# A change to a kernel

A Trainium2 kernel in raw Bass. Each change is traced through the code before it is run; then its result is given, and at the end why.

## The inputs

From the reference program:

~~~python
D_MODEL = 1024
BATCH = 1
SEQ = 2048
DEPTH = 1
DEC_BATCH = 1
DEC_SEQ = 64
PAST_LEN = 512
CHUNK = 64
N_MIXERS = 4
EPS = 1e-6
HG_HEADS = 8
HG_DK = 128
HG_DV = D_MODEL // HG_HEADS
RET_HEADS = 4
RET_DK = D_MODEL // RET_HEADS
RET_DV = 2 * D_MODEL // RET_HEADS
ROPE_BASE = 10000.0
CONV_WIDTH = 3
FOX_HEADS = 16
FOX_DH = D_MODEL // FOX_HEADS
FOX_BIAS_INIT = 2.0
Q_BLOCK = 128
D_FF = ((8 * D_MODEL + 3 * 256 - 1) // (3 * 256)) * 256
kernel_name = 'hybrid_streaming_encoder_step'
F32 = jnp.float32
_drawn_inputs = setup_inputs
def setup_inputs(seed: int = 0) -> dict:
    key = jax.random.key(seed)
    ks = jax.random.split(key, 32)
    D = D_MODEL
    def nrm(k, shape, scale):
        return scale * jax.random.normal(k, shape, F32)
    hg_in = 2 * HG_HEADS * HG_DK + 2 * HG_HEADS * HG_DV
    ret_in = 2 * RET_HEADS * RET_DK + 2 * RET_HEADS * RET_DV
    return {
        'x_prompt': nrm(ks[0], (BATCH, SEQ, D), 1.0),
        'x_sample': nrm(ks[1], (DEC_BATCH, DEC_SEQ, D), 1.0),
        'state_hgrn': nrm(ks[2], (DEC_BATCH, HG_HEADS, HG_DK, HG_DV), 0.5),
        'state_ret': nrm(ks[3], (DEC_BATCH, RET_HEADS, RET_DK, RET_DV), 0.3),
        'state_conv': nrm(ks[4], (DEC_BATCH, CONV_WIDTH - 1, D), 1.0),
        'cache_fox_k': nrm(ks[5], (DEC_BATCH, PAST_LEN, FOX_HEADS, FOX_DH), 1.0),
        'cache_fox_v': nrm(ks[6], (DEC_BATCH, PAST_LEN, FOX_HEADS, FOX_DH), 1.0),
        'cache_fox_logf': jax.nn.log_sigmoid(FOX_BIAS_INIT + nrm(ks[7], (DEC_BATCH, PAST_LEN, FOX_HEADS), 1.0)),
        'norm_mix': 1.0 + nrm(ks[8], (DEPTH, D), 0.02),
        'norm_ffn': 1.0 + nrm(ks[9], (DEPTH, D), 0.02),
        'hg_w_in': nrm(ks[10], (D, hg_in), D ** -0.5),
        'hg_lower_bounds': nrm(ks[11], (DEPTH + 1, HG_HEADS * HG_DK), 0.1),
        'hg_out_gain': 1.0 + nrm(ks[12], (HG_DV,), 0.02),
        'hg_w_out': nrm(ks[13], (HG_HEADS * HG_DV, D), (HG_HEADS * HG_DV) ** -0.5),
        'ret_w_in': nrm(ks[14], (D, ret_in), D ** -0.5),
        'ret_gn_gain': 1.0 + nrm(ks[15], (RET_HEADS * RET_DV,), 0.02),
        'ret_w_out': nrm(ks[16], (RET_HEADS * RET_DV, D), (RET_HEADS * RET_DV) ** -0.5),
        'conv_w_in': nrm(ks[17], (D, 3 * D), D ** -0.5),
        'conv_w': nrm(ks[18], (CONV_WIDTH, D), CONV_WIDTH ** -0.5),
        'conv_w_out': nrm(ks[19], (D, D), D ** -0.5),
        'fox_w_in': nrm(ks[20], (D, 3 * D + FOX_HEADS), D ** -0.5),
        'fox_b_f': FOX_BIAS_INIT + nrm(ks[21], (FOX_HEADS,), 0.1),
        'fox_q_gain': 1.0 + nrm(ks[22], (FOX_DH,), 0.02),
        'fox_k_gain': 1.0 + nrm(ks[23], (FOX_DH,), 0.02),
        'fox_w_out': nrm(ks[24], (D, D), D ** -0.5),
        'ffn_w_gu': nrm(ks[25], (DEPTH, D, 2 * D_FF), D ** -0.5),
        'ffn_w_down': nrm(ks[26], (DEPTH, D_FF, D), D_FF ** -0.5),
    }
def setup_inputs(seed=0):
    import zlib
    import numpy as np
    out = dict(_drawn_inputs(seed))
    spreads = {}
    factors = {'norm_ffn': 4.343, 'hg_out_gain': 5.404}
    for name, (base, spread) in spreads.items():
        noise = np.random.default_rng([zlib.crc32(name.encode()), seed]).standard_normal(out[name].shape)
        drawn = base * np.exp(spread * noise) if base else spread * noise
        out[name] = __import__('jax').numpy.asarray(drawn.astype(out[name].dtype))
    for name, factor in factors.items():
        out[name] = (out[name] * factor).astype(out[name].dtype)
    return out
~~~

## The kernel

This version passes the check below. Parts that the changes do not touch are left out, as marked.

~~~python
import concourse.bass as bass
from concourse import mybir
F32 = mybir.dt.float32
F32R = mybir.dt.float32r
U32 = mybir.dt.uint32
ALU = mybir.AluOpType
ACT = mybir.ActivationFunctionType
P = 128
EPS = 1e-6
D = 1024
KT = D // P
HEADS = 8
CH = 64
SEQ, DEC = 2048, 64
BLOCKS = 4
TB = SEQ // BLOCKS
T0 = TB + DEC
FF = 2816
FT = FF // P
KP = 4
RING = 4
P_HEAD, P_OUT, P_GU, P_DN = 8, 2, 4, 6
OUT0 = HEADS * P_HEAD
GU0 = OUT0 + KT * P_OUT
DN0 = GU0 + FT * P_GU
PIECES = DN0 + KT * P_DN
LEAD = RING - 1
PAIRS = TB // P
def hybrid_layer(nc, x_t, w_all, gain_mix, gain_ffn, bounds, out_gain, state_in, y_t, state_p, state_s,
# ... lines 30 to 40 left out
    h_hi, _ = place("h_hi", [P, KT, T0], F32R)
    h_lo, _ = place("h_lo", [P, KT, T0], F32R)
    xres, _ = place("xres", [P, KT, T0])
# ... lines 44 to 54 left out
    xrstd, _ = place("xrstd", [P, T0])
    ebuf, _ = place("ebuf", [P, 2, T0])
    fbuf, _ = place("fbuf", [P, 2, T0])
    gmix, _ = place("gmix", [P, KT])
    gffn, _ = place("gffn", [P, KT])
# ... lines 60 to 69 left out
    a_hi, a_mid = place("a_hi", [P, FT, T0], F32R)
    a_lo, a_end = place("a_lo", [P, FT, T0], F32R)
    assert at[0] <= nc.sbuf_usable_end, (at[0], nc.sbuf_usable_end)
    over = [[a_at + HEADS * T0 * 4, a_mid], [a_mid + HEADS * T0 * 4, a_end]]
    def mixer(name, shape):
        for o in over:
            t, end = None, o[0]
            size = 4
            for n in shape[1:]:
                size *= n
            if o[0] + size <= o[1]:
                t, o[0] = place(name, shape, F32, offset=o[0])
                return t
        raise ValueError(name)
# ... lines 84 to 95 left out
    kf = mixer("kf", [P, T0])
    ke = mixer("ke", [P, T0])
    qe = mixer("qe", [P, T0])
    v_t = mixer("v_t", [P, T0])
    v_tok = mixer("v_tok", [P, PAIRS + 1, P])
    osq = mixer("osq", [P, T0])
    orstd = mixer("orstd", [P, T0])
    oscale = mixer("oscale", [P, T0])
    y32 = mixer("y32", [P, T0])
    ssum = mixer("ssum", [P, P])
    f_norm = mixer("f_norm", [P, T0])
    g_norm = mixer("g_norm", [P, T0])
    q_scale = mixer("q_scale", [P, T0])
    e_mid = mixer("e_mid", [P, 2 * PAIRS + 1])
    coef = mixer("coef", [P, 2 * PAIRS])
    ps = [nc.alloc_psum_tensor(f"ps{s}", [P, 2, 512], F32) for s in range(2)]
    ps_o = nc.alloc_psum_tensor("ps_o", [P, 512], F32)
    ps_s = nc.alloc_psum_tensor("ps_s", [P, 512], F32)
    ps_k = nc.alloc_psum_tensor("ps_k", [P, 512], F32)
    ps_u = nc.alloc_psum_tensor("ps_u", [P, 512], F32)
    sem = nc.alloc_semaphore
    x_first = [sem(f"x_first{m}") for m in range(KT)]
    smp_loaded, const_loaded, gains_loaded = sem("smp_loaded"), sem("const_loaded"), sem("gains_loaded")
    x_loaded = [sem("x_loaded_even"), sem("x_loaded_odd")]
    y_stored = [sem("y_stored_even"), sem("y_stored_odd")]
    w_loaded = [sem(f"w_loaded{r}") for r in range(RING)]
    w_hi_ready, w_lo_ready, pieces_done = sem("w_hi_ready"), sem("w_lo_ready"), sem("pieces_done")
# ... lines 123 to 127 left out
    f_norm_ready, g_norm_ready, q_scale_ready = sem("f_norm_ready"), sem("g_norm_ready"), sem("q_scale_ready")
# ... lines 129 to 131 left out
    ke_ready, qe_ready, coef_ready = sem("ke_ready"), sem("qe_ready"), sem("coef_ready")
    v_t_ready, v_turned, v_tok_ready = sem("v_t_ready"), sem("v_turned"), sem("v_tok_ready")
    vs_turned, vs_tok_ready = sem("vs_turned"), sem("vs_tok_ready")
# ... lines 135 to 137 left out
    ssum_ready = sem("ssum_ready")
    smid_ready = sem("smid_ready")
    osq_ready, oms_done, oln_ready, orstd_ready = sem("osq_ready"), sem("oms_done"), sem("oln_ready"), sem("orstd_ready")
    oscale_ready, y32_ready, y_hi_ready, y_lo_ready = sem("oscale_ready"), sem("y32_ready"), sem("y_hi_ready"), sem("y_lo_ready")
    x1_ready, y_added = sem("x1_ready"), sem("y_added")
    gate_norm_ready, silu_ready, silu_scaled, a32_ready = sem("gate_norm_ready"), sem("silu_ready"), sem("silu_scaled"), sem("a32_ready")
# ... lines 144 to 146 left out
    zeros_ready, zeros_stored, carried_stored = sem("zeros_ready"), sem("zeros_stored"), sem("carried_stored")
    def first(b):
        return isinstance(b, int)
    def pairs_of(b):
        return PAIRS + 1 if first(b) else PAIRS
    def pair_no(b, h, p):
        return (PAIRS + 1) * h + p if first(b) else HEADS + HEADS * PAIRS * b + PAIRS * h + p
    def sum_no(b, h, c):
        return (2 * PAIRS + 1) * h + c if first(b) else HEADS + 2 * PAIRS * HEADS * b + 2 * PAIRS * h + c
    def state_no(b, h, i):
        return (2 * PAIRS + 3) * h + i if first(b) else 2 * HEADS + (2 * PAIRS + 1) * (HEADS * b + h) + i
    def wait(eng, s, value):
        if not (isinstance(value, int) and value <= 0):
# ... lines 160 to 167 stand in the diff
        @block.tensor
        def _(pe):
            def norm_sum(b, T, nth):
                pe.wait_ge(ssq_ready, (KT + 1) * (nth + 1))
                for bank, c, n in halves(T):
                    mm = pe.matmul((ps_o if bank == 0 else ps_k)[:, 0:n], ones[:], ssq[:, c:c + n], start=True, stop=True)
                mm.then_inc(xms_ready, 1)
# ... lines 175 to 181 stand in the diff
                if first(b):
                    wait(pe, oln_ready, h)
# ... lines 184 to 212 left out
            def outputs(b, h, p):
                pe.wait_ge(sc_ready, pair_no(b, h, p) + 1)
                if p < PAIRS:
# ... lines 216 to 219 left out
                    pe.matmul(o, v_tok[:, p, :], sc[:, p % 2, :], start=True, stop=False)
                    pe.matmul(o[:, 0:CH], smid[:, 2 * p, :], qe[:, p * P:p * P + CH], start=False, stop=False)
# ... lines 222 to 229 stand in the diff
            def out_square_sum(b, h):
                pe.wait_ge(osq_ready, HEADS * b + h + 1)
                mm = pe.matmul(ps_s[:, 0:TB], ones[:], osq[:, 0:TB], start=True, stop=True)
# ... lines 233 to 235 left out
            def recurrence(b, h, u):
                n = pairs_of(b)
                if u == 0:
                    turn_values(b, h)
                if 0 <= u - 2 < n:
                    outputs(b, h, u - 2)
                if 0 <= u - 1 < n:
                    update(b, h, u - 1)
                if u < n:
                    scores(b, h, u)
                    turn_keys(b, h, u)
                if u == n + 2:
                    out_square_sum(b, h)
# ... lines 249 to 332 stand in the diff
                head(b, T, 1, True)
# ... lines 334 to 347 stand in the diff
                    for s in range(2):
                        pe.wait_ge(y_added, KT * b + 2 * i + s + 1)
# ... lines 350 to 362 left out
        def _(act):
# ... lines 364 to 371 left out
            def residual_tile(m, T, nth, s, gains):
                nc.scalar.activation(h_hi[:, m, 0:T], xres[:, m, 0:T], ACT.Copy, scale=gains[:, hsl(m)]).then_inc(h_hi_ready, 1)
                wait(act, ssq_ready, (KT + 1) * nth + m)
                act.sem_inc(passed)
                nc.scalar.activation(ebuf[:, s, 0:T], xres[:, m, 0:T], ACT.Square).then_inc(xsq_ready, 1)
# ... lines 377 to 384 left out
            def keys_by_frame(b, h, p):
                act.wait_ge(k_turned, pair_no(b, h, p) + 1)
                wait(act, update_done, pair_no(b, h, p))
                last = nc.scalar.activation(kx[0:CH, 0, :], ps_k[0:CH, 0:P], ACT.Copy)
                if p < PAIRS:
                    last = nc.scalar.activation(kx[CH:P, 1, :], ps_k[CH:P, 0:P], ACT.Copy)
                last.then_inc(kx_ready, 1)
            def out_squares(b, h):
                act.wait_ge(out_done, pair_no(b, h, pairs_of(b)))
# ... lines 394 to 400 stand in the diff
                act.wait_ge(oms_done, G + 1)
                wait(act, oscale_ready, G)
                last = nc.scalar.activation(orstd[:, 0:TB], ps_s[:], ACT.Ln, bias=eps[:], scale=1.0 / P)
                if first(b):
                    last = nc.scalar.activation(orstd[:, TB:T0], ps_k[:, 0:CH], ACT.Ln, bias=eps[:], scale=1.0 / P)
# ... lines 406 to 414 left out
            def recurrence(b, h, u):
                n = pairs_of(b)
                if u == 0:
                    values_by_frame(b, h)
                if u < n:
                    keys_by_frame(b, h, u)
                if u == n + 1:
                    out_squares(b, h)
            def head(b, T, h, recur):
                G = HEADS * b + h
                for u in range(P_HEAD):
# ... lines 426 to 431 stand in the diff
                        act.wait_ge(f_norm_ready, G + 1)
                        wait(act, kf_ready, G)
                        wait(act, logf_ready, G)
                        nc.scalar.activation(sig_f[:, 0:T], f_norm[:, 0:T], ACT.Sigmoid).then_inc(sig_f_ready, 1)
                    if u == 4:
                        act.wait_ge(g_norm_ready, G + 1)
                        wait(act, gate_ready, G)
                        nc.scalar.activation(sig_g[:, 0:T], g_norm[:, 0:T], ACT.Sigmoid).then_inc(sig_g_ready, 1)
                        act.preload_act_table_set("natural_log_exp_and_others")
# ... lines 441 to 447 stand in the diff
                        nc.scalar.activation(e_neg[:, 0:T], grel[:, 0:T], ACT.Exp, scale=-1.0).then_inc(e_ready, 1)
                        wait(act, q_scale_ready, G)
                        if recur:
# ... lines 451 to 457 left out
            def hsl(h):
                return slice(h, h + 1) if isinstance(h, int) else bass.ds(h, 1)
            def split(b, n0, turns, u):
                r = (u + LEAD) % RING
# ... lines 462 to 475 stand in the diff
                for s in range(2):
                    j = 2 * i + s
                    for u in range(P_GU):
                        split(b, GU0 + 2 * P_GU * i + P_GU * s, GU0 // RING + j, u)
                        if u == 2:
                            if isinstance(j, int) and j == 0:
                                norm(b, T, 2 * b + 1)
                            act.wait_ge(gate_norm_ready, FT * b + j + 1)
# ... lines 484 to 489 stand in the diff
                with act.Fori(2, HEADS) as h:
# ... lines 491 to 518 stand in the diff
                act.wait_ge(w_loaded[u], 16)
                nc.scalar.activation(w_hi[:, u, :, :], w_raw[:, u, :, :], ACT.Copy).then_inc(w_hi_ready, 1)
# ... lines 521 to 525 left out
            act.wait_ge(bound_ready, 1)
# ... lines 527 to 532 stand in the diff
                r = (u + LEAD) % RING
                dve.wait_ge(w_hi_ready, PIECES * b + n0 + u + LEAD + 1)
                nc.vector.tensor_tensor(w_lo[:, r, :, :], w_raw[:, r, :, :], w_hi[:, r, :, :].bitcast(F32), ALU.subtract).then_inc(w_lo_ready, 1)
            def residual_tile(m, T, nth, gains):
                dve.wait_ge(h_hi_ready, KT * nth + m + 1)
                nc.vector.scalar_tensor_tensor(out=h_lo[:, m, 0:T], in0=xres[:, m, 0:T], scalar=gains[:, hsl(m)],
                                               in1=h_hi[:, m, 0:T].bitcast(F32), op0=ALU.mult, op1=ALU.subtract).then_inc(h_lo_ready, 1)
# ... lines 540 to 571 left out
            def finish_output(b, T, h, par):
# ... lines 573 to 575 left out
                nc.vector.scalar_tensor_tensor(out=oscale[:, 0:T], in0=orstd[:, 0:T], scalar=ogain[:], in1=gate[:, par, 0:T],
                                               op0=ALU.mult, op1=ALU.mult).then_inc(oscale_ready, 1)
                dve.wait_ge(oscale_ready, G + 1)
# ... lines 579 to 585 stand in the diff
            def recurrence(b, h, u):
                n = pairs_of(b)
                if u == 0:
                    first_state(b, h)
                if 0 <= u - 1 < n:
                    next_states(b, h, u - 1)
                if u < n:
                    keep_scores(b, h, u)
            def head(b, T, h, recur, par):
# ... lines 595 to 601 stand in the diff
                        dve.wait_ge(pieces_done, PIECES * b + P_HEAD * h + 2)
# ... lines 603 to 613 stand in the diff
                    if u == 5:
                        dve.wait_ge(logf_ready, G + 1)
                        wait(dve, e_ready, 3 * G)
                        nc.vector.tensor_tensor_scan(gcum[:, 0:T], scan_keep[:, 0:T], logf[:, 0:T], 0.0, ALU.mult, ALU.add).then_inc(gcum_ready, 1)
                        dve.wait_ge(gcum_ready, G + 1)
                        nc.vector.tensor_tensor(grel[:, 0:T].rearrange("p (c t) -> p c t", t=CH), chunks,
# ... lines 620 to 631 stand in the diff
                        last_pos = e_pos[:, 0:TB].rearrange("p (c t) -> p c t", t=CH)[:, 0:2 * PAIRS - 1, CH - 1]
                        nc.vector.tensor_tensor(coef[:, 0:2 * PAIRS - 1], last_pos, e_mid[:, 1:2 * PAIRS], ALU.mult).then_inc(coef_ready, 1)
                dve.wait_ge(pieces_done, PIECES * b + P_HEAD * (h + 1))
# ... lines 635 to 656 stand in the diff
                    j = 2 * i + s
                    wait(dve, y_stored[s], 16 * (KT // 2) * b + 1)
                    for u in range(P_GU):
                        split_lo(b, GU0 + 2 * P_GU * i, P_GU * s + u)
                        if u == 2:
                            if isinstance(j, int) and j == 0:
# ... lines 663 to 676 stand in the diff
                with dve.Fori(0, (HEADS - 2) // 2) as i:
                    for odd in range(2):
# ... lines 679 to 704 stand in the diff
            for s in range(2):
                nc.vector.memset(sc[:, s, :], 0.0).then_inc(y_stored[s], 1)
            dve.wait_ge(y_added, 2)
# ... lines 708 to 720 stand in the diff
                nc.vector.tensor_tensor(bnd[:, r, :], bnd[:, r, :], bmax[:], ALU.subtract).then_inc(bound_step, 1)
# ... lines 722 to 737 left out
        def _(pool):
# ... lines 739 to 748 left out
            def head(b, T, h, par):
# ... lines 750 to 759 left out
                wait(pool, qe_ready, G)
# ... lines 761 to 772 stand in the diff
                        pool.wait_ge(silu_ready, FT * b + 2 * i + s + 1)
                        nc.gpsimd.tensor_tensor(ebuf[:, s, 0:T], ebuf[:, s, 0:T], xrstd[:, 0:T], ALU.mult).then_inc(silu_scaled, 1)
# ... lines 775 to 790 left out
            sum_squares(0, T0)
# ... lines 792 to 799 stand in the diff
                block_program(b, TB)
            pool.wait_ge(carried_stored, 16 * len(carried))
        @block.sync
        def _(sp):
            w_view = w_all.rearrange("n p (k f) -> n p k f", k=KP)
            x_view = x_t.rearrange("(k p) t -> k p t", p=P)
            y_view = y_t.rearrange("(k p) t -> k p t", p=P)
            def load_piece(b, n, u, r, skip=False):
                if not skip:
                    sp.wait_ge(w_lo_ready, PIECES * b + n + u - RING + 1)
                sp.dma_start(w_raw[:, r, :, :], w_view[n + u]).then_inc(w_loaded[r], 16)
            def block_program(b, T):
# ... lines 812 to 821 left out
                col = 0 if first(b) else T0 + TB * (b - 1)
# ... lines 823 to 825 left out
                with sp.Fori(0, KT // 2) as i:
                    for s in range(2):
                        for u in range(LEAD, P_DN + LEAD):
# ... lines 829 to 850 stand in the diff
            block_program(0, T0)
            with sp.Fori(1, BLOCKS) as b:
# ... lines 853 to 858 left out
def _weights_in_order(np, w_in, w_out, w_gu, w_down):
    def pieces(w, col, tiles):
        a = w[:, col:col + P].reshape(-1, P, P)
        pad = -a.shape[0] % KP
        if pad:
            a = np.concatenate([a, np.zeros((pad, P, P), a.dtype)])
        return a.reshape(-1, KP, P, P).transpose(0, 2, 1, 3).reshape(-1, P, KP * P)
    out = []
# ... lines 867 to 874 stand in the diff
    for m in range(KT):
        out.append(pieces(w_down, m * P, FT))
    w = np.concatenate(out)
    return np.concatenate([w, w[:LEAD]])
def kernel(x_prompt, x_sample, state_hgrn, state_ret, state_conv, cache_fox_k, cache_fox_v, cache_fox_logf,
# ... lines 880 to 887 left out
    xp, xs, s_in, g_mix, g_ffn, w_in, bounds, o_gain, w_out, w_gu, w_down = f
# ... lines 889 to 904 left out
    ins = {k: nc.dram_tensor(k, a.shape, F32, kind="ExternalInput").ap() for k, a in arrays.items()}
    def output(name, shape):
        return nc.dram_tensor(name, shape, F32, kind="ExternalOutput").ap()
    carried = [(ins.pop(f"{k}_in"), output(f"{k}_out", (P, a.size // P))) for k, a in handed.items()]
# ... lines 909 to 922 left out
~~~

## The check

Each version is built for the chip and then run in the instruction-level simulator with its race detector on. The run must end, and the outputs must be finite and agree with the reference within bounds. A version can fail by a data race, a semaphore race, a deadlock, NaN or inf, wrong values, a read of memory that it has not written, or a refusal by the build. The simulator fills memory that was never written with NaN and refuses most reads of bytes that still belong to an earlier tile. The race detector takes semaphore waits and drains, with what follows from them, as order. Queue order serves between TensorE's matmuls and transposes, except in the row-tile case below; on another engine it does not order a compute instruction's write after an earlier compute instruction's read, whatever the distance. It also counts as data races, when nothing orders them, two engines on one PSUM bank and 32-partition quadrant, reads included; two matmuls from different row tiles of one tiling mode into one bank and quadrant; and two Pool instructions in which different Q7 cores both read or both write the same 16 partitions, the cores being counted from each operand's start partition. A wait on an engine's compute instruction covers its earlier compute instructions. Most reads of SBUF or PSUM bytes last written under another tensor's name are refused, padding included.

## Change 1, to the kernel above

~~~diff
--- before.py
+++ after.py
@@ -160,8 +160,10 @@
             eng.wait_ge(s, value)
     def halves(T):
         return [(0, 0, T)] if T <= 512 else [(0, 0, T // 2), (1, T // 2, T // 2)]
+    def slot(b, n):
+        return n % 2 if first(b) else n
     def psv(s, T):
-        return ps[s][:, 0, 0:T] if T <= 512 else ps[s][:, :, 0:T // 2]
+        return ps[s % 2][:, s // 2, 0:T] if T <= 512 else ps[s][:, :, 0:T // 2]
     def sbv(ap, T):
         return ap if T <= 512 else ap.rearrange("p (a n) -> p a n", a=2)
     with nc.Block() as block:
@@ -175,7 +177,6 @@
             def turn_values(b, h):
                 pe.wait_ge(v_t_ready, HEADS * b + h + 1)
                 wait(pe, ssum_ready, sum_no(b, h, 0))
-                wait(pe, y32_ready, HEADS * b + h)
                 for p in range(PAIRS):
                     mm = pe.transpose(ps_u[:, p * P:(p + 1) * P], v_t[:, p * P:(p + 1) * P], ident[:])
                 mm.then_inc(v_turned, 1)
@@ -222,8 +223,7 @@
                     mm = pe.matmul(o[:, CH:P], smid[:, 2 * p + 1, :], qe[:, p * P + CH:(p + 1) * P], start=False, stop=True)
                 else:
                     pe.wait_ge(smid_ready, state_no(b, h, 2 * PAIRS + 2))
-                    pe.wait_ge(ssum_ready, sum_no(b, h, 2 * PAIRS + 1))
-                    o = ps_u[:, 2 * P:2 * P + CH]
+                    o = ps_k[:, 2 * P:2 * P + CH]
                     pe.matmul(o, v_tok[0:CH, p, :], sc[0:CH, p % 2, 0:CH], start=True, stop=False)
                     mm = pe.matmul(o, smid[:, 2 * PAIRS, :], qe[:, TB:T0], start=False, stop=True)
                 mm.then_inc(out_done, 1)
@@ -249,84 +249,94 @@
             def head(b, T, h, recur):
                 G = HEADS * b + h
                 for t in range(4):
-                    if t == 0 and recur:
-                        pe.wait_ge(v_t_ready, G)
-                    elif t == 1 and recur:
-                        pe.wait_ge(qe_ready, G)
-                    elif t == 0:
-                        pe.wait_ge(y_added, HEADS * b + 1)
-                    elif t == 1:
-                        pe.wait_ge(y_added, HEADS * b + 2)
-                    elif t == 2:
-                        pe.wait_ge(f_norm_ready, G + 1)
-                    elif t == 3:
-                        pe.wait_ge(g_norm_ready, G + 1)
+                    if not recur and t < 2:
+                        pe.wait_ge(y_added, KT * b + t + 1)
+                    elif first(b):
+                        if t == 0:
+                            pe.wait_ge(v_t_ready, G)
+                        elif t == 1:
+                            pe.wait_ge(qe_ready, G)
+                        elif t == 2:
+                            pe.wait_ge(f_norm_ready, G + 1)
+                        else:
+                            pe.wait_ge(g_norm_ready, G + 1)
+                    elif recur:
+                        pe.wait_ge((f_norm_ready, g_norm_ready, v_t_ready, qe_ready)[t], G)
+                    else:
+                        pe.wait_ge(a32_ready, FT * b)
                     for half in range(2):
                         u = 2 * t + half
-                        piece(b, T, t % 2, P_HEAD * h + u, u % RING, half, KT, h_hi, h_lo,
+                        piece(b, T, slot(b, t), P_HEAD * h + u, u % RING, half, KT, h_hi, h_lo,
                               2 * KT * b if u < 2 and not recur else None)
                         if recur:
                             recurrence(b, h - 1, u)
                         elif u == 1:
                             norm_sum(b, T, 2 * b)
             last_mm = [None]
-            def products(T, slot, ring, kk, k, stop, part_hi, part_lo):
+            def products(T, s, ring, kk, k, stop, part_hi, part_lo):
                 for bank, c, n in halves(T):
-                    o = ps[slot][:, bank, 0:n]
+                    o = ps[s % 2][:, s // 2 + bank, 0:n]
                     hh, hl = part_hi[:, k, c:c + n], part_lo[:, k, c:c + n]
                     pe.matmul(o, w_hi[:, ring, kk, :], hh, start=(k == 0), stop=False)
                     pe.matmul(o, w_hi[:, ring, kk, :], hl, start=False, stop=False)
                     last_mm[0] = pe.matmul(o, w_lo[:, ring, kk, :], hh, start=False, stop=stop)
-            def piece(b, T, slot, n, ring, j, tiles, part_hi, part_lo, part_wait=None):
+            def piece(b, T, s, n, ring, j, tiles, part_hi, part_lo, part_wait=None):
                 pe.wait_ge(w_lo_ready, PIECES * b + n + 1)
                 for kk in range(min(KP, tiles - j * KP)):
                     k = j * KP + kk
                     if part_wait is not None:
                         pe.wait_ge(h_lo_ready, part_wait + k + 1)
-                    products(T, slot, ring, kk, k, k == tiles - 1, part_hi, part_lo)
+                    products(T, s, ring, kk, k, k == tiles - 1, part_hi, part_lo)
                 last_mm[0].then_inc(pieces_done, 1)
             def last_head(b, T):
                 h = HEADS - 1
-                recurrence(b, h, 0)
-                steps = pairs_of(b) + 2
-                for u in range(1, steps + 1):
-                    for g in range(14 * (u - 1) // steps, 14 * u // steps):
-                        slot, k = g // 7, g % 7
+                pieces = ((0, 0), (1, 0), (0, 1), (1, 1), (2, 0), (3, 0))
+                parts = [(n, m, KP * half + kk) for n, (m, half) in enumerate(pieces) for kk in range(KP)
+                         if KP * half + kk < h and (m < 2 or not first(b))]
+                share = (4, 2, 2, 2, 2, 1, 1, 0) if first(b) else (4, 2, 2, 2, 2, 2, 1)
+                for u in range(pairs_of(b) + 4):
+                    take = share[u] if u < len(share) else len(parts)
+                    for n, m, k in parts[:take]:
+                        if k % KP == 0:
+                            pe.wait_ge(w_lo_ready, PIECES * b + OUT0 + n + 1)
                         if k == 0:
-                            pe.wait_ge(w_lo_ready, PIECES * b + OUT0 + 2 * slot + 1)
-                            if slot == 0:
-                                pe.wait_ge(v_t_ready, HEADS * (b + 1))
-                                pe.wait_ge(y_lo_ready, HEADS * b + h - 1)
+                            if first(b):
+                                pe.wait_ge((v_t_ready, qe_ready)[m], HEADS * (b + 1))
                             else:
-                                pe.wait_ge(qe_ready, HEADS * (b + 1))
-                        elif k == KP:
-                            pe.wait_ge(w_lo_ready, PIECES * b + OUT0 + 2 * slot + 2)
-                        elif k == 6 and slot == 0:
+                                pe.wait_ge((f_norm_ready, g_norm_ready, v_t_ready, qe_ready)[m], HEADS * (b + 1))
+                        if n == 0 and k == 0:
+                            pe.wait_ge(y_lo_ready, HEADS * b + h - 1)
+                        if n == 2 and k == h - 1:
                             pe.wait_ge(y_lo_ready, HEADS * b + h)
-                        products(T, slot, 2 * slot + k // KP, k % KP, k, False, a_hi, a_lo)
-                        if g == KP - 1:
+                        products(T, slot(b, m), n % RING, k % KP, k, False, a_hi, a_lo)
+                        if n < 2 and k == KP - 1:
                             last_mm[0].then_inc(pieces_done, 1)
-                    recurrence(b, h, u)
+                    parts = parts[take:]
+                    if u < pairs_of(b) + 3:
+                        recurrence(b, h, u)
                 pe.wait_ge(y_lo_ready, HEADS * (b + 1))
-                for slot in range(2):
-                    products(T, slot, 2 * slot + 1, KP - 1, KT - 1, True, a_hi, a_lo)
-                last_mm[0].then_inc(pieces_done, 3)
-            def gate_up(b, T, j):
-                for half in range(P_GU):
+                for m in range(2):
+                    products(T, slot(b, m), 2 + m, KP - 1, KT - 1, True, a_hi, a_lo)
+                    last_mm[0].then_inc(pieces_done, 1 if first(b) or m == 0 else 3)
+            def output_tiles(b, T, i, begun):
+                for n in range(2 if begun else 0, 2 * P_OUT):
+                    half, m = n // 2, n % 2
                     if half == 0:
-                        if isinstance(j, int) and j == 0:
-                            pe.wait_ge(x1_ready, KT * b + KT + 1)
-                        else:
-                            pe.wait_ge(gate_norm_ready, FT * b + j)
-                    if half == 2:
-                        if isinstance(j, int) and j == 0:
-                            pe.wait_ge(x1_ready, KT * b + KT + 2)
-                        else:
-                            pe.wait_ge(a32_ready, FT * b + j)
-                    start = isinstance(j, int) and j == 0 and half < 2
-                    piece(b, T, half // 2, GU0 + P_GU * j + half, half, half % 2, KT, h_hi, h_lo,
-                          KT * (2 * b + 1) if start else None)
-                    if start and half == 1:
+                        pe.wait_ge(x1_ready, KT * b + 2 * i + m + 1)
+                    piece(b, T, slot(b, 2 + m) if isinstance(i, int) else m,
+                          OUT0 + 2 * P_OUT * i + n, n, half, KT, a_hi, a_lo)
+            def gate_up(b, T, j, par):
+                start = isinstance(j, int) and j == 0
+                for n in range(P_GU):
+                    if start and n % 2 == 0:
+                        pe.wait_ge(x1_ready, KT * b + KT + 1 + n // 2)
+                    elif n == 0:
+                        wait(pe, gate_norm_ready, FT * b + j if first(b) else FT * b + j - 1)
+                    elif n == 2:
+                        wait(pe, a32_ready, FT * b + j if first(b) else FT * b + j - 1)
+                    piece(b, T, slot(b, 2 * par + n // 2), GU0 + P_GU * j + n, n, n % 2, KT, h_hi, h_lo,
+                          KT * (2 * b + 1) if start and n < 2 else None)
+                    if start and n == 1:
                         norm_sum(b, T, 2 * b + 1)
             def block_program(b, T):
                 head(b, T, 0, False)
@@ -334,14 +344,14 @@
                 with pe.Fori(2, HEADS) as h:
                     head(b, T, h, True)
                 last_head(b, T)
-                with pe.Fori(1, KT // 2) as i:
-                    for s in range(2):
-                        pe.wait_ge(x1_ready, KT * b + 2 * i + s + 1)
-                        for j in range(P_OUT):
-                            piece(b, T, s, OUT0 + 2 * P_OUT * i + P_OUT * s + j, P_OUT * s + j, j, KT, a_hi, a_lo)
-                gate_up(b, T, 0)
-                with pe.Fori(1, FT) as j:
-                    gate_up(b, T, j)
+                output_tiles(b, T, 1, not first(b))
+                with pe.Fori(2, KT // 2) as i:
+                    output_tiles(b, T, i, False)
+                for j in range(2):
+                    gate_up(b, T, j, j)
+                with pe.Fori(1, FT // 2) as i:
+                    for par in range(2):
+                        gate_up(b, T, 2 * i + par, par)
                 with pe.Fori(0, KT // 2) as i:
                     pe.wait_ge(gate_norm_ready, FT * (b + 1))
                     pe.wait_ge(a_lo_ready, FT * (b + 1) - 2)
@@ -394,7 +404,7 @@
                 wait(act, oms_done, HEADS * b + h)
                 last = nc.scalar.activation(osq[:, 0:TB], ps_o[:], ACT.Square)
                 if first(b):
-                    last = nc.scalar.activation(osq[:, TB:T0], ps_u[:, 2 * P:2 * P + CH], ACT.Square)
+                    last = nc.scalar.activation(osq[:, TB:T0], ps_k[:, 2 * P:2 * P + CH], ACT.Square)
                 last.then_inc(osq_ready, 1)
             def out_rstd(b, h):
                 G = HEADS * b + h
@@ -426,6 +436,8 @@
                     split(b, P_HEAD * h, (P_HEAD // RING) * h, u)
                     if recur:
                         recurrence(b, h - 1, u)
+                    elif u == 1 and not first(b):
+                        next_tile(b - 1, KT - 1, KT // 2 - 1, 1)
                     elif u == 2:
                         norm(b, T, 2 * b)
                     if u == 3:
@@ -441,7 +453,7 @@
                         act.wait_ge(sig_f_ready, G + 1)
                         wait(act, gcum_ready, G)
                         nc.scalar.activation(logf[:, 0:T], sig_f[:, 0:T], ACT.Ln, bias=lb[:, hsl(h)], scale=oml[:, hsl(h)]).then_inc(logf_ready, 1)
-                    if u == 5:
+                    if u == 6:
                         nch = T // CH
                         act.wait_ge(grel_ready, G + 1)
                         wait(act, ke_ready, G)
@@ -462,14 +474,12 @@
                 act.wait_ge(w_loaded[r], 16 * ((PIECES // RING) * b + turns + (u + LEAD) // RING + 1))
                 wait(act, pieces_done, PIECES * b + n0 + u)
                 nc.scalar.activation(w_hi[:, r, :, :], w_raw[:, r, :, :], ACT.Copy).then_inc(w_hi_ready, 1)
-            def output_tiles(b, T, i, skip=0):
+            def output_pieces(b, i, start, end):
+                for u in range(start, end):
+                    split(b, OUT0 + 2 * P_OUT * i, OUT0 // RING + i, u)
+            def output_tiles(b, T, i):
                 for s in range(2):
                     m = 2 * i + s
-                    for u in range(P_OUT):
-                        if P_OUT * s + u >= skip:
-                            split(b, OUT0 + 2 * P_OUT * i, OUT0 // RING + i, P_OUT * s + u)
-                    if skip and s == 0:
-                        split(b, OUT0, OUT0 // RING, 2)
                     act.wait_ge(x1_ready, KT * b + m + 3)
                     residual_tile(m, T, 2 * b + 1, s, gffn)
             def gate_up(b, T, i):
@@ -484,6 +494,17 @@
                             nc.scalar.activation(ebuf[:, s, 0:T], ebuf[:, s, 0:T], ACT.Silu).then_inc(silu_ready, 1)
                     act.wait_ge(a32_ready, FT * b + j + 1)
                     nc.scalar.activation(a_hi[:, j, 0:T], fbuf[:, s, 0:T], ACT.Copy).then_inc(a_hi_ready, 1)
+            def next_tile(b, m, i, s):
+                act.wait_ge(x_loaded[s], 16 * ((KT // 2) * b + i + 1))
+                residual_tile(m, TB, 2 * b + 2, s, gmix)
+            def down(b, i):
+                for s in range(2):
+                    for u in range(P_DN):
+                        split(b, DN0 + 2 * P_DN * i, DN0 // RING + 3 * i, P_DN * s + u)
+                        if u == 2 and s == 1:
+                            next_tile(b, 2 * i, i, 0)
+                        elif u == 2 and not isinstance(i, int):
+                            next_tile(b, 2 * i - 1, i - 1, 1)
             def block_program(b, T):
                 head(b, T, 0, False)
                 head(b, T, 1, True)
@@ -491,28 +512,29 @@
                     head(b, T, h, True)
                 for u in range(pairs_of(b) + 3):
                     recurrence(b, HEADS - 1, u)
-                    if u == 0:
-                        split(b, OUT0, OUT0 // RING, 0)
-                    if u == 3:
-                        split(b, OUT0, OUT0 // RING, 1)
+                    if u in (0, 1, 3):
+                        split(b, OUT0, OUT0 // RING, (u + 1) // 2)
                 out_rstd(b, HEADS - 1)
                 y_part(b, T, HEADS - 1)
-                output_tiles(b, T, 0, 3)
-                with act.Fori(1, KT // 2) as i:
+                ahead = 1 if first(b) else 2
+                output_pieces(b, 0, 3, 4)
+                output_pieces(b, 1, 0, ahead)
+                output_tiles(b, T, 0)
+                output_pieces(b, 1, ahead, 2 * P_OUT)
+                output_tiles(b, T, 1)
+                with act.Fori(2, KT // 2) as i:
+                    output_pieces(b, i, 0, 2 * P_OUT)
                     output_tiles(b, T, i)
                 if first(b):
                     act.wait_ge(states_stored, 16)
                 gate_up(b, T, 0)
                 with act.Fori(1, FT // 2) as i:
                     gate_up(b, T, i)
-                with act.Fori(0, KT // 2) as i:
-                    for s in range(2):
-                        m = 2 * i + s
-                        for u in range(P_DN):
-                            split(b, DN0 + 2 * P_DN * i, DN0 // RING + 3 * i, P_DN * s + u)
-                        act.wait_ge(x_loaded[s], 16 * ((KT // 2) * b + i + 1))
-                        residual_tile(m, TB, 2 * b + 2, s, gmix)
-            act.wait_ge(gains_loaded, 32)
+                down(b, 0)
+                with act.Fori(1, KT // 2) as i:
+                    down(b, i)
+            act.preload_act_table_set("natural_log_exp_and_others")
+            act.wait_ge(gains_loaded, 16)
             act.wait_ge(dve_const, 1)
             act.wait_ge(pool_const, 3)
             for u in range(LEAD):
@@ -527,6 +549,7 @@
             block_program(0, T0)
             with act.Fori(1, BLOCKS) as b:
                 block_program(b, TB)
+            next_tile(BLOCKS - 1, KT - 1, KT // 2 - 1, 1)
         @block.vector
         def _(dve):
             def split_lo(b, n0, u):
@@ -579,7 +602,7 @@
                 wait(dve, y_lo_ready, G)
                 last = nc.vector.tensor_tensor(y32[:, 0:TB], ps_o[:], oscale[:, 0:TB], ALU.mult)
                 if first(b):
-                    last = nc.vector.tensor_tensor(y32[:, TB:T0], ps_u[:, 2 * P:2 * P + CH], oscale[:, TB:T0], ALU.mult)
+                    last = nc.vector.tensor_tensor(y32[:, TB:T0], ps_k[:, 2 * P:2 * P + CH], oscale[:, TB:T0], ALU.mult)
                 last.then_inc(y32_ready, 1)
                 dve.wait_ge(y_hi_ready, G + 1)
                 nc.vector.tensor_tensor(a_lo[:, h, 0:T], y32[:, 0:T], a_hi[:, h, 0:T].bitcast(F32), ALU.subtract).then_inc(y_lo_ready, 1)
@@ -595,7 +618,16 @@
                 G = HEADS * b + h
                 chunks = gcum[:, 0:T].rearrange("p (c t) -> p c t", t=CH)
                 for u in range(P_HEAD):
+                    if u == 5:
+                        dve.wait_ge(pieces_done, PIECES * b + P_HEAD * h + 6)
+                        if recur:
+                            dve.wait_ge(v_turned, G)
+                            if first(b):
+                                dve.wait_ge(vs_turned, h)
+                        nc.vector.tensor_tensor(sbv(v_t[:, 0:T], T), psv(slot(b, 2), T), sbv(xrstd[:, 0:T], T), ALU.mult).then_inc(v_t_ready, 1)
                     split_lo(b, P_HEAD * h, u)
+                    if u == 1 and not recur and not first(b):
+                        residual_tile(KT - 1, TB, 2 * b, gmix)
                     if recur:
                         recurrence(b, h - 1, u)
                     if u == 2:
@@ -603,11 +635,11 @@
                         if not recur:
                             dve.wait_ge(xrstd_ready, 2 * b + 1)
                         wait(dve, sig_f_ready, G)
-                        nc.vector.tensor_tensor(sbv(f_norm[:, 0:T], T), psv(0, T), sbv(xrstd[:, 0:T], T), ALU.mult).then_inc(f_norm_ready, 1)
+                        nc.vector.tensor_tensor(sbv(f_norm[:, 0:T], T), psv(slot(b, 0), T), sbv(xrstd[:, 0:T], T), ALU.mult).then_inc(f_norm_ready, 1)
                     if u == 4:
                         dve.wait_ge(pieces_done, PIECES * b + P_HEAD * h + 4)
                         wait(dve, gate_ready, G)
-                        nc.vector.tensor_tensor(sbv(g_norm[:, 0:T], T), psv(1, T), sbv(xrstd[:, 0:T], T), ALU.mult).then_inc(g_norm_ready, 1)
+                        nc.vector.tensor_tensor(sbv(g_norm[:, 0:T], T), psv(slot(b, 1), T), sbv(xrstd[:, 0:T], T), ALU.mult).then_inc(g_norm_ready, 1)
                         dve.wait_ge(sig_f_ready, G + 1)
                         wait(dve, ke_ready, G)
                         nc.vector.tensor_scalar(kf[:, 0:T], sig_f[:, 0:T], lbm1[:, hsl(h)], oml[:, hsl(h)], ALU.mult, ALU.add).then_inc(kf_ready, 1)
@@ -620,12 +652,6 @@
                                                 chunks[:, :, CH // 2:CH // 2 + 1].broadcast_to([P, T // CH, CH]),
                                                 ALU.subtract).then_inc(grel_ready, 1)
                     if u == 6:
-                        dve.wait_ge(pieces_done, PIECES * b + P_HEAD * h + 6)
-                        if recur:
-                            dve.wait_ge(v_turned, G)
-                            if first(b):
-                                dve.wait_ge(vs_turned, h)
-                        nc.vector.tensor_tensor(sbv(v_t[:, 0:T], T), psv(0, T), sbv(xrstd[:, 0:T], T), ALU.mult).then_inc(v_t_ready, 1)
                         dve.wait_ge(e_ready, 3 * G + 3)
                         if recur:
                             dve.wait_ge(smid_ready, state_no(b, h, 0))
@@ -635,22 +661,21 @@
                 dve.wait_ge(q_scale_ready, G + 1)
                 if recur:
                     dve.wait_ge(out_done, pair_no(b, h - 1, pairs_of(b)))
-                nc.vector.tensor_tensor(sbv(qe[:, 0:T], T), psv(1, T), sbv(q_scale[:, 0:T], T), ALU.mult).then_inc(qe_ready, 1)
+                nc.vector.tensor_tensor(sbv(qe[:, 0:T], T), psv(slot(b, 3), T), sbv(q_scale[:, 0:T], T), ALU.mult).then_inc(qe_ready, 1)
                 if recur:
                     finish_output(b, T, h - 1, 1 - par)
             def hsl(h):
                 return slice(h, h + 1) if isinstance(h, int) else bass.ds(h, 1)
-            def output_tiles(b, T, i, skip=0):
+            def output_pieces(b, i, start, end):
+                for u in range(start, end):
+                    split_lo(b, OUT0 + 2 * P_OUT * i, u)
+            def output_tiles(b, T, i):
                 for s in range(2):
                     m = 2 * i + s
-                    for u in range(P_OUT):
-                        if P_OUT * s + u >= skip:
-                            split_lo(b, OUT0 + 2 * P_OUT * i, P_OUT * s + u)
-                    if skip and s == 0:
-                        split_lo(b, OUT0, 2)
-                    dve.wait_ge(pieces_done, PIECES * b + OUT0 + P_OUT * (m + 1))
+                    dve.wait_ge(pieces_done, PIECES * b + OUT0 + 2 * P_OUT * i + P_OUT + 1 + s)
                     x = sbv(xres[:, m, 0:T], T)
-                    nc.vector.tensor_tensor(x, psv(s, T), x, ALU.add).then_inc(x1_ready, 1)
+                    out = psv(slot(b, 2 + s) if isinstance(i, int) and i == 1 else s, T)
+                    nc.vector.tensor_tensor(x, out, x, ALU.add).then_inc(x1_ready, 1)
                     residual_tile(m, T, 2 * b + 1, gffn)
             def gate_up(b, T, i):
                 for s in range(2):
@@ -663,14 +688,26 @@
                                 dve.wait_ge(xrstd_ready, 2 * b + 2)
                             wait(dve, a32_ready, FT * b + j - 1)
                             dve.wait_ge(pieces_done, PIECES * b + GU0 + P_GU * j + 2)
-                            nc.vector.tensor_tensor(sbv(ebuf[:, s, 0:T], T), psv(0, T), sbv(xrstd[:, 0:T], T), ALU.mult).then_inc(gate_norm_ready, 1)
+                            nc.vector.tensor_tensor(sbv(ebuf[:, s, 0:T], T), psv(slot(b, 2 * s), T), sbv(xrstd[:, 0:T], T), ALU.mult).then_inc(gate_norm_ready, 1)
                     dve.wait_ge(silu_scaled, FT * b + j + 1)
                     wait(dve, a_lo_ready, FT * b + j - 1)
                     dve.wait_ge(pieces_done, PIECES * b + GU0 + P_GU * (j + 1))
-                    nc.vector.tensor_tensor(sbv(fbuf[:, s, 0:T], T), psv(1, T), sbv(ebuf[:, s, 0:T], T), ALU.mult).then_inc(a32_ready, 1)
+                    nc.vector.tensor_tensor(sbv(fbuf[:, s, 0:T], T), psv(slot(b, 2 * s + 1), T), sbv(ebuf[:, s, 0:T], T), ALU.mult).then_inc(a32_ready, 1)
                     dve.wait_ge(a32_ready, FT * b + j + 1)
                     dve.wait_ge(a_hi_ready, FT * b + j + 1)
                     nc.vector.tensor_tensor(a_lo[:, j, 0:T], fbuf[:, s, 0:T], a_hi[:, j, 0:T].bitcast(F32), ALU.subtract).then_inc(a_lo_ready, 1)
+            def down(b, T, i):
+                for s in range(2):
+                    m = 2 * i + s
+                    for u in range(P_DN):
+                        split_lo(b, DN0 + 2 * P_DN * i, P_DN * s + u)
+                        if u == 2 and s == 1:
+                            residual_tile(2 * i, TB, 2 * b + 2, gmix)
+                        elif u == 2 and not isinstance(i, int):
+                            residual_tile(2 * i - 1, TB, 2 * b + 2, gmix)
+                    dve.wait_ge(pieces_done, PIECES * b + DN0 + P_DN * (m + 1))
+                    wait(dve, y_stored[s], 16 * ((KT // 2) * b + i) + 1)
+                    nc.vector.tensor_tensor(sbv(fbuf[:, s, 0:T], T), psv(s, T), sbv(xres[:, m, 0:T], T), ALU.add).then_inc(y_added, 1)
             def block_program(b, T):
                 head(b, T, 0, False, 0)
                 head(b, T, 1, True, 1)
@@ -679,26 +716,24 @@
                         head(b, T, 2 * i + 2 + odd, True, odd)
                 for u in range(pairs_of(b) + 3):
                     recurrence(b, HEADS - 1, u)
-                    if u == 0:
-                        split_lo(b, OUT0, 0)
-                    if u == 3:
-                        split_lo(b, OUT0, 1)
+                    if u in (0, 1, 3):
+                        split_lo(b, OUT0, (u + 1) // 2)
                 finish_output(b, T, HEADS - 1, 1)
-                output_tiles(b, T, 0, 3)
-                with dve.Fori(1, KT // 2) as i:
+                ahead = 1 if first(b) else 2
+                output_pieces(b, 0, 3, 4)
+                output_pieces(b, 1, 0, ahead)
+                output_tiles(b, T, 0)
+                output_pieces(b, 1, ahead, 2 * P_OUT)
+                output_tiles(b, T, 1)
+                with dve.Fori(2, KT // 2) as i:
+                    output_pieces(b, i, 0, 2 * P_OUT)
                     output_tiles(b, T, i)
                 gate_up(b, T, 0)
                 with dve.Fori(1, FT // 2) as i:
                     gate_up(b, T, i)
-                with dve.Fori(0, KT // 2) as i:
-                    for s in range(2):
-                        m = 2 * i + s
-                        for u in range(P_DN):
-                            split_lo(b, DN0 + 2 * P_DN * i, P_DN * s + u)
-                        dve.wait_ge(pieces_done, PIECES * b + DN0 + P_DN * (m + 1))
-                        dve.wait_ge(y_stored[s], 16 * ((KT // 2) * b + i) + 1)
-                        nc.vector.tensor_tensor(sbv(fbuf[:, s, 0:T], T), psv(s, T), sbv(xres[:, m, 0:T], T), ALU.add).then_inc(y_added, 1)
-                        residual_tile(m, TB, 2 * b + 2, gmix)
+                down(b, T, 0)
+                with dve.Fori(1, KT // 2) as i:
+                    down(b, T, i)
             nc.vector.memset(eps[:], EPS).then_inc(dve_const, 1)
             nc.vector.memset(ones[:], 1.0).then_inc(x1_ready, 2)
             nc.vector.memset(state[:], 0.0).then_inc(y_added, 2)
@@ -708,13 +743,13 @@
             for s in range(2):
                 dve.wait_ge(y_stored[s], 1)
             dve.wait_ge(pool_const, 8)
-            dve.wait_ge(gains_loaded, 32)
+            dve.wait_ge(gains_loaded, 16)
             for u in range(LEAD):
                 dve.wait_ge(w_hi_ready, u + 1)
                 nc.vector.tensor_tensor(w_lo[:, u, :, :], w_raw[:, u, :, :], w_hi[:, u, :, :].bitcast(F32), ALU.subtract).then_inc(w_lo_ready, 1)
                 for m in ((0, 1, 2), (3, 4, 5), (6, 7))[u]:
                     residual_tile(m, T0, 0, gmix)
-            dve.wait_ge(const_loaded, 16 * 2)
+            dve.wait_ge(const_loaded, 16 * 3)
             nc.vector.tensor_tensor(bmax[:], bnd[:, 0, :], bnd[:, 1, :], ALU.max).then_inc(bound_step, 1)
             dve.wait_ge(bound_step, 1)
             for r in range(2):
@@ -761,12 +796,21 @@
                 nc.gpsimd.tensor_tensor(q_scale[:, 0:T], e_pos[:, 0:T], xrstd[:, 0:T], ALU.mult).then_inc(q_scale_ready, 1)
             def hsl(h):
                 return slice(h, h + 1) if isinstance(h, int) else bass.ds(h, 1)
+            def hand_on(which):
+                for src, dst in which:
+                    pool.dma_start(dst, src).then_inc(carried_stored, 16)
             def block_program(b, T):
                 head(b, T, 0, 0)
+                if first(b):
+                    hand_on(carried[0:1])
                 head(b, T, 1, 1)
+                if first(b):
+                    hand_on(carried[1:3])
                 with pool.Fori(0, (HEADS - 2) // 2) as i:
                     for odd in range(2):
                         head(b, T, 2 * i + 2 + odd, odd)
+                if first(b):
+                    hand_on(carried[3:])
                 sum_squares(2 * b + 1, T)
                 with pool.Fori(0, FT // 2) as i:
                     for s in range(2):
@@ -792,8 +836,6 @@
             pool.wait_ge(zeros_ready, 1)
             pool.dma_start(zero_ret, zeros[:]).then_inc(zeros_stored, 16)
             pool.dma_start(zero_conv, zeros[:, 0:zero_conv.shape[1]]).then_inc(zeros_stored, 16)
-            for src, dst in carried:
-                pool.dma_start(dst, src).then_inc(carried_stored, 16)
             pool.wait_ge(bound_step, 7)
             block_program(0, T0)
             with pool.Fori(1, BLOCKS) as b:
@@ -829,22 +871,22 @@
                             load_piece(b, DN0 + 2 * P_DN * i, P_DN * s + u, (P_DN * s + u) % RING)
                         m = 2 * i + s
                         sp.wait_ge(y_added, KT * b + m + 3)
-                        src = y_view[m, :, 0:T] if first(b) else y_view[m, :, bass.ds(col, T)]
-                        sp.dma_start(src, fbuf[:, s, 0:T]).then_inc(y_stored[s], 16)
                         sp.wait_ge(xsq_ready, KT * (2 * b + 2) + m - 1)
                         xsrc = x_view[m, :, nxt:nxt + TB] if first(b) else x_view[m, :, bass.ds(nxt, TB)]
                         sp.dma_start(xres[:, m, 0:TB], xsrc).then_inc(x_loaded[s], 16)
+                        src = y_view[m, :, 0:T] if first(b) else y_view[m, :, bass.ds(col, T)]
+                        sp.dma_start(src, fbuf[:, s, 0:T]).then_inc(y_stored[s], 16)
             def first_tile(k):
                 sp.dma_start(xres[:, k, :], x_view[k, :, 0:T0]).then_inc(x_first[k], 16)
+            load_piece(0, 0, 0, 0, skip=True)
             sp.dma_start(gmix[:], gain_mix).then_inc(gains_loaded, 16)
-            sp.dma_start(gffn[:], gain_ffn).then_inc(gains_loaded, 16)
-            load_piece(0, 0, 0, 0, skip=True)
             for k in range(4):
                 first_tile(k)
             load_piece(0, 0, 1, 1, skip=True)
             for k in range(4, KT):
                 first_tile(k)
             load_piece(0, 0, 2, 2, skip=True)
+            sp.dma_start(gffn[:], gain_ffn).then_inc(const_loaded, 16)
             sp.dma_start(bnd[:], bounds).then_inc(const_loaded, 16)
             sp.dma_start(ogain[:], out_gain).then_inc(const_loaded, 16)
             sp.dma_start(state_smp[:], state_in).then_inc(smp_loaded, 16)
@@ -867,8 +909,9 @@
     for h in range(HEADS):
         for kind in (1, 3, 2, 0):
             out.append(pieces(w_in, kind * D + h * P, KT))
-    for m in range(KT):
-        out.append(pieces(w_out, m * P, KT))
+    for m in range(0, KT, 2):
+        pair = np.stack([pieces(w_out, (m + s) * P, KT) for s in range(2)], axis=1)
+        out.append(pair.reshape(-1, P, KP * P))
     for j in range(FT):
         out.append(pieces(w_gu, j * P, KT))
         out.append(pieces(w_gu, FF + j * P, KT))
~~~

### Trace

1. Hunks in order.
- `slot`, `psv`: in blocks b≥1, slot n is `ps[n%2]` bank `n//2`; block 0 keeps two slots of two banks.
- `turn_values` loses its `y32_ready` wait.
- The sample output `o` moves from `ps_u` to `ps_k[:, 256:320]` and loses the `ssum_ready` wait.
- PE `head`, `last_head`, `output_tiles`, `gate_up`: new slots, waits, piece order.
- ACT: `out_squares` reads `ps_k`; the exps move to u==6; `next_tile` is deferred; `gains_loaded` 32→16.
- DVE: `finish_output` reads `ps_k`; `v_t` moves to u==5; `down` defers `residual_tile`; `const_loaded` 48.
- Pool: carried DMAs spread over block 0.
- SP: x load before y store; `gffn` counts on `const_loaded`.
- Host: `w_out` pieces ordered (m0,half0),(m1,half0),(m0,half1),(m1,half1).

2. Users of `ps_k` in block 0 (n = 5 pairs, p = 4 the sample). PE: `turn_keys` (body left out; ACT's `keys_by_frame` reads `ps_k[.., 0:P]`), the second half of `norm_sum`, now `o`, and the sample part of `out_square_sum` (left out; `out_rstd` reads `ps_k[:, 0:CH]`). For the head being recurred, g, inside head(g+1): u=4 `turn_keys(4)`, u=5 `update(4)`, u=6 `outputs(4)`, u=7 `out_square_sum`.

3. Does the write of `o` at u=6 collide with ACT's read `ps_k[0:CH, 0:P]` for pair 4? `update(4)` precedes it on PE and consumes `kx`; its wait on `kx_ready` is in lines left out. Nothing printed opens a gap.

4. ACT `out_squares` reads `ps_k[:, 256:320]` after `out_done ≥ pair_no(b,h,5)`; PE's `out_square_sum` waits `osq_ready`, so that pair is ordered. Its `start=True` matmul clears the bank's written bits; the Trainium skill, PSUM page, states that this clears bits and leaves data, and `o`'s group has ended, so columns 256:320 survive.

5. DVE reads `ps_k[:, 256:320]` in `finish_output`; ACT reads `ps_k[:, 0:CH]` in `out_rstd`. Two readers on one bank count as a race. DVE's read follows `dve.wait_ge(oscale_ready, G + 1)`, and `oscale` reads `orstd`, which ACT's Ln from `ps_k` produces. DVE's wait for `orstd` orders them.

6. Who touches `ps_k` after DVE's read? PE `recurrence(b, g+1, 0)` in head(g+2): `turn_values`, `scores(0)`, `turn_keys(0)`. Formerly `wait(pe, y32_ready, HEADS*b+h)` at the top of `turn_values` put all three after DVE's `y32` of head h−1. It guarded `ps_u[256:320]`, which no longer needs it, but the same data now sits in the bank `turn_keys` writes. Trace with g=0, PE in head(2), `recurrence(0,1,0)`.
- DVE order at the end of head(1): `qe` of head 1 (`qe_ready` = 2), then `finish_output(0)`: `oscale`, `y32` from `ps_o`, `y32` from `ps_k`, `y32_ready` = 1, wait `y_hi_ready`, `a_lo`. Then head(2) u=0: `split_lo(16, 0)`, which raises `w_lo_ready` to 16+0+3+1 = 20.
- PE head(2) t=0: `v_t_ready ≥ 2`, raised at u=5 of DVE head(1), before `finish_output`. Piece 16 waits `w_lo_ready ≥ 17`, raised by `split_lo(8, 5)` (8+5+4 = 17), also earlier.
- `turn_values(0,1)`: `v_t_ready ≥ 2`; `ssum_ready ≥ sum_no(0,1,0)` = 9, the sums of head 0, produced in `next_states` at u≤5 of head(1). Earlier as well.
- `scores(0,1,0)` needs `qe` of head 1: `qe_ready ≥ 2`, the instruction just before `finish_output`. `turn_keys` needs `ke` of head 1, produced within head(1) or by Pool.
No printed wait reaches `y32_ready` = 1. PE's first printed wait that covers it is `w_lo_ready ≥ 20` at piece 19, u=3. The bodies of `scores` and `turn_keys` are left out. A printed `wait(pe, oln_ready, h)` under `first(b)` covers ACT's Ln read of `ps_k`, which comes before `oscale` and so before DVE's read; it does not cover it. The passing version had no DVE read of `ps_k`, and the diff adds no wait in those bodies.

7. The consequence. After Ln of head 0, DVE waits for `orstd`, computes `oscale`, then reads `ps_k` on all 128 partitions. PE, released by `oln_ready ≥ 1`, transposes into `ps_k[:, 0:P]`, and ACT's `keys_by_frame(0,1,0)` reads it after `k_turned`. Columns differ, but the PSUM page of the Trainium skill says the guard is bank × quadrant, not address. A PE write stands unordered against a DVE read of the same bank. ACT's side: `y_part(0)` waits `y32_ready` and, if it stands at the end of ACT head(1) (lines left out), orders ACT's read; PE's write would be covered only through a wait on a later ACT instruction. Piece 16 needs `w_hi` from ACT `split(8,5)`, earlier than that. The PE write stays open.

8. Was `ps_o` also guarded by the removed wait? `outputs(g+1, 0)` runs at u=2, after `sc_ready` of pair 0, which DVE's `keep_scores` raises in head(g+2) u=0, after `finish_output(g)`. Closed by `pe.wait_ge(sc_ready, ...)`.

9. The removed `ssum_ready` wait in `outputs` protected `ps_u` against DVE reads; `o` has left that bank.

10. `last_head`, block 0: parts number 4+4+3+3 = 14; `share` sums to 14. Piece n=2 starts at u=3, waiting `w_lo_ready ≥ 67`, from `split_lo(56, 7)` = 56+7+4 = 67. n=3 starts at u=4 (parts 10, 11), needing 68 = `split_lo(OUT0, 0)` at DVE u=0. `pieces_done`: 2+1+1 = 4. For b≥1: 14+8 = 22 parts; `share` takes 15, u=7 the last 7; n=4 needs `split_lo(OUT0,1)`, with ACT waiting `pieces_done ≥ 65`; n=5 needs u=3's split, waiting 66. Increments 2+1+3 = 6, and `output_tiles(begun)` adds n=2,3: 8 in all. Counts agree.

11. DVE `output_tiles` waits `OUT0+4i+3+s`, matching the half-1 pieces. `output_pieces(0,3,4)` needs 67 and `ahead` needs 68 (block 0) or 69 ≤ 70 (b≥1); all come after `y_lo_ready` and before any `x1_ready` wait. Rings: (OUT0+n)%4 = n%4.

12. `gate_up` for b≥1: tile j reuses slots 2·par, 2·par+1 of tile j−2, and its waits `FT*b+j-1` name tile j−2's reads. j=1 uses slots 2, 3, last read for output tiles 2, 3, covered by `x1_ready ≥ KT*b+9`. `head(b,0)` t≥2 waits `a32_ready ≥ FT*b`.

13. Deferred residuals: `h_hi_ready` order stays 0..7 per norm; tile 7 lands at u=1 of the next head 0, and PE piece 1 waits `h_lo_ready` for k=7 after needing only `w_lo_ready ≥ PIECES*b+2`; ACT's `split(0,1)` waits piece 0 only. No cycle. The last tile of block 3 gets no DVE part, and nothing printed waits for it.

14. `gffn`: DVE waits `const_loaded ≥ 48`, all three DMAs; ACT follows through `bound_ready`.

15. Weighing. Counts, slots and piece order close. The one open place is step 6–7: DVE's new read of `ps_k[:, 256:320]` against PE's `turn_keys` write into that bank at u=0 of head(2), block 0, with the only printed covering wait removed. It rests partly on the unprinted bodies of `scores` and `turn_keys`. The forecast is a PSUM bank race, first at the handover from head 0 to head 1.

Verdict before the run: it fails with a data race (chance of passing: 30 in 100).

### Result

The version failed with a data race.

~~~text
PsumBankConflict: PSUM bank conflict (core 0): DVE READ(ps_k) and the earlier PE WRITE(ps_k) both use PSUM bank 6, partitions 0-31, and nothing orders them: the earlier instruction is PE instruction #455 and engine DVE is only synchronized with PE instructions through #426.
Prior Instruction I-651 :  PE Matmult out=[dt.float32@ps_k_set:[[512, 64], [1, 128]]] in=[dt.float32@ident_56_set:[[128, 128], [1, 128]], dt.float32@v_t_93_set+512:[[576, 128], [1, 64]]] start_tensor_calc=True stop_tensor_calc=True is_transpose=True tile_size=(128, 64) tile_position=(0, 0)  update:S[vs_turned]++1
Current Instruction I-5701 : DVE TensorTensor out=[dt.float32@y32_98_set+512:[[576, 128], [1, 64]]] in=[dt.float32@ps_k_set+256:[[512, 128], [1, 64]], dt.float32@oscale_97_set+512:[[576, 128], [1, 64]]] op=AluOpType.mult  update:S[y32_ready]++1
~~~

## Trying a fix

Steps 6 and 7 found this fault. DVE I-5701 is the `y32` read at `ps_k+256`; PE I-651, #455, raises `vs_turned`, so it is the sample-value transpose inside `turn_values`, earlier than the suspected `turn_keys`. DVE's order covers only #426. Block 0 must wait for `y32_ready` before that transpose.

~~~diff
--- before.py
+++ after.py
@@ -183,4 +183,5 @@
                 if first(b):
                     wait(pe, oln_ready, h)
+                    wait(pe, y32_ready, h)
                     pe.sem_inc(passed)
                     pe.transpose(ps_k[0:CH, 0:P], v_t[:, TB:T0], ident[:]).then_inc(vs_turned, 1)
~~~

In block 0 the wait puts DVE's `ps_k` read of head h-1 before the sample transpose, and so before the later key turns and ACT's reads of them. The count is h, one per finished head; DVE reaches it without PE's next recurrence, so no cycle appears. Later blocks keep the wait removed: there the old wait also covered ACT's Ln read of `ps_s`, and the left-out `scores` body likely carries its own. That is the main risk. Chance of passing: 72 in 100.

The patched version passed the check.

The pass confirms that ordering DVE's `ps_k` read ahead of block 0's sample transpose cures the fault, and the check found no other; the patched version was not run on a chip. It gives up only block 0's overlap of that transpose, and the later PE work, with `y32`. The patch's hunk prints I-651 right after `wait(pe, oln_ready, h)`, which stands in the body of `turn_values`. What orders `ps_s` in later blocks stays unprinted. No printed line shows another place to mend.

## Why change 1 failed

In the kernel before the change, `wait(pe, y32_ready, HEADS * b + h)` put all of `turn_values` after DVE's `y32` of the previous head, and no printed DVE line read `ps_k`. Change 1 gave DVE a read of `ps_k[:, 2 * P:2 * P + CH]` for `y32` and dropped that wait, so nothing ordered the read against the next head's sample transpose into `ps_k[0:CH, 0:P]`. The deciding rule, from the check and the Trainium skill's PSUM page: two engines on one bank and quadrant need ordering even at disjoint columns. On a chip the PSUM page says such an overlap raises `PSUM_COLLISION` (status 1004) and mostly gives the reader wrong data.

The trace in hindsight. Steps 6 and 7 decided it. The PE write was misnamed: step 15 blames "PE's `turn_keys` write", while the message names the sample transpose that raises `vs_turned`. Step 2's list of `ps_k` users omits it, and step 7's "transposes into `ps_k[:, 0:P]`" happens to fit its columns. Whether `turn_keys` also races in the failing version was not tested alone; in the patched version it follows the same wait in PE's order. The counts in steps 6 and 10 to 12 recount correctly (17, 20, 9; 14, 22, 15, 67, 68). Steps 3, 6 and 7 rested on left-out bodies, and the runs do not show what `scores`, `turn_keys` or `update` wait for. Step 6 is wrong that PE's first printed covering wait is `w_lo_ready ≥ 20` at u=3: by step 8's own account, `pe.wait_ge(sc_ready, ...)` in `outputs` at u=2 already follows `finish_output`, though it too comes after `turn_values` at u=0.

To carry over. When data moves to another PSUM bank and a wait is dropped because the old bank no longer needs it, list every engine's access to the new bank, at any column, and check that each one by another engine in a shared 32-partition quadrant is ordered against the moved write and the moved reads.
